# A change to a kernel

A Trainium2 kernel in raw Bass. Each change is traced through the code before it is run; then its result is given, and at the end why.

## The inputs

From the reference program:

~~~python
D_MODEL = 1024
BATCH = 1
SEQ = 256
DEPTH = 1
D_MIX = D_MODEL
D_CONV = D_MIX // 2
D_RET = D_MIX - D_CONV
N_RET_HEADS = 4
RET_HEAD_DIM = D_RET // N_RET_HEADS
CONV_WIDTH = 31
CHUNK = 128
D_FF = ((8 * D_MODEL // 3 + 255) // 256) * 256
D_PLE = 256
ROPE_BASE = 10000.0
EPS = 1e-6
D_IN = 2 * D_CONV + 4 * D_RET
DEPTH_2 = 2
GRID_W = 64
CTX_LEN = 256
N_MIXERS = 2
HEAD_DIM = 64
DA_HEADS = D_MODEL // (2 * HEAD_DIM)
NA_HEADS = D_MODEL // HEAD_DIM
NA_WIN_ROWS = 8
NA_WIN_COLS = 16
D_FF_2 = ((8 * D_MODEL + 3 * 256 - 1) // (3 * 256)) * 256
ROPE_THETA = 10000.0
Q_BLOCK = 128
_drawn_inputs = setup_inputs
def setup_inputs(seed=0):
    out = dict(first_inputs(seed))
    for name, value in second_inputs(seed + 1).items():
        if name != "x":
            out[name + "_2"] = value
    return out
def setup_inputs(seed=0):
    import zlib
    import numpy as np
    out = dict(_drawn_inputs(seed))
    spreads = {}
    factors = {'mix_pre_norm': 4.377,
     'conv_dw_b': 4.599,
     'conv_ln_w': 8.0,
     'conv_ln_b': 8.0,
     'mix_post_norm': 7.416,
     'ffn_pre_norm': 7.502,
     'ffn_post_norm': 8.0,
     'ple_post_norm': 8.0,
     'ada_b_2': 4.408,
     'norm_mix_2': 8.0,
     'norm_ffn_2': 5.067,
     'da_lambda_q1_2': 7.526,
     'da_lambda_k1_2': 8.0,
     'da_subln_2': 8.0,
     'na_rpb_2': 200.0,
     'norm_final_2': 23.274}
    for name, (base, spread) in spreads.items():
        noise = np.random.default_rng([zlib.crc32(name.encode()), seed]).standard_normal(out[name].shape)
        drawn = base * np.exp(spread * noise) if base else spread * noise
        out[name] = __import__('jax').numpy.asarray(drawn.astype(out[name].dtype))
    for name, factor in factors.items():
        out[name] = (out[name] * factor).astype(out[name].dtype)
    return out
~~~

## The kernel

This version passes the check below. Parts that the changes do not touch are left out, as marked.

~~~python
from contextlib import ExitStack
import numpy as np
import concourse.bass as bass
from concourse import mybir
F32 = mybir.dt.float32
F32R = mybir.dt.float32r
BF16 = mybir.dt.bfloat16
ALU = mybir.AluOpType
ACT = mybir.ActivationFunctionType
AX_X = mybir.AxisListType.X
P = 128
D = 1024
KT = D // P
SEQ = 256
NT = 2 * SEQ
FF = 2816
FT = FF // P
EPS = 1e-6
HALF = 4
SLOTS = 4
CONV_W = 31
CONV_T = 4
RET_H = 4
DA_H = 8
NA_H = 16
LAM_INIT = 0.2
NEG = -1.0e37
PHASES = [("in_u", 4), ("in_f", 6), ("in_v", 2), ("out", 4), ("pp", 1), ("gu", 22), ("dn", 12), ("pg", 4)]
for _l in range(2):
    PHASES += [(f"q{_l}", 4), (f"k{_l}", 4), (f"v{_l}", 4), (f"wo{_l}", 4), (f"gu{_l}", 22), (f"dn{_l}", 12)]
class Phase:
    def __init__(self, name, step0, steps, pair0):
        self.name, self.step0, self.steps, self.pair0 = name, step0, steps, pair0
        self.per_pair = 3 if name.startswith("dn") else 1
        self.body = 1 if name == "pp" else 2 * self.per_pair
        self.iters = steps // self.body
        self.pairs = 0 if name == "pp" else steps // self.per_pair
def plan():
    out, step, pair = {}, 0, 0
    for name, steps in PHASES:
        out[name] = ph = Phase(name, step, steps, pair)
        step += steps
        pair += ph.pairs
    return out, step
PH, STEPS = plan()
UNITS = 2 * STEPS
PP0 = 2 * PH["pp"].step0
PP_ROW = 2 * PH["pg"].step0 - 2
PP_BANKS = (0, 1, 0, 7)
RET_BANKS = (0, 1, 0, 1)
Q0, QP0 = 2 * PH["q0"].step0, PH["q0"].pair0
V1 = 2 * PH["v1"].step0
CHUNKS, CHUNK = 4, 6
WOVEN = CHUNK * (CHUNKS - 1)
ATT0 = 3 * DA_H
AHEAD = 4
def chunk_unit(n):
    j, m, half = n // CHUNK, n % CHUNK // 2, n % 2
    return Q0 + 8 * m + 2 * j + half
def set_of(w):
    return 1 if w >= WOVEN and w % 2 else 0
CTX_TILES = (range(0, 3), range(3, 6), range(6, KT))
XL_COUNT = {"m0": 6 * KT, "f0": 8 * KT, "m1": 10 * KT, "f1": 11 * KT}
SPREAD = ["pre1", "post1", "fpre1", "fpost1", "ple1", "m0", "f0", "m1", "f1", "final"]
SUMMED = {"post1": "out", "fpost1": "dn", "ple1": "pg", "f0": "wo0", "m1": "dn0", "f1": "wo1", "final": "dn1"}
NORMS = ["pre1", "c0", "post1", "fpre1", "fpost1", "ple1", "m0", "f0", "m1", "f1", "final"]
PCOLS = [("mix_pre", KT), ("mix_post", KT), ("ffn_pre", KT), ("ffn_post", KT), ("ple_post", KT), ("final", KT),
         ("n_mix", 2 * KT), ("n_ffn", 2 * KT), ("ada_b", 96), ("conv_w", CONV_T * CONV_W), ("conv_b", CONV_T),
         ("ln_w", CONV_T), ("ln_b", CONV_T), ("subln", 1), ("lam", 256)]
PAT = {}
_at = 0
for _n, _w in PCOLS:
    PAT[_n] = (_at, _w)
    _at += _w
NPAR = _at
ADA_UNITS = 6 * D // P
ADA_SLOTS = 4
GU_LOOP = 7
ADA_WOVEN = {"out": (1, 2, 0, 2), "gu": (1, 2, 2, 2 * GU_LOOP), "gx": (3, 4, 2 + 2 * GU_LOOP, 3 * (PH["gu"].iters - GU_LOOP))}
# ... lines 80 to 86 stand in the diff
    ADA_WOVEN[_n] = (_per, _slots, _at, _per * PH[_n].pairs)
    _at += _per * PH[_n].pairs
ADA_EARLY = ADA_WOVEN["gu0"][2]
assert _at == 2 * ADA_UNITS and ADA_EARLY == 5 * KT
def ada_row(a):
    return a + (0 if a < 2 * KT or a >= 5 * KT else KT if a < 4 * KT else -2 * KT)
def section(l, part):
    return KT * ([0, 1, 4, 2, 3, 5][part] if l == 0 else part)
def last_tenant(name, s):
    last = None
    for other, (_, slots, a0, units) in ADA_WOVEN.items():
        if other == name:
            return last
        if s < slots:
            last = max(a for a in range(a0, a0 + units) if (a - a0) % slots == s)
def slot_tenants(name, s):
    n = 0
    for other, (_, slots, _, units) in ADA_WOVEN.items():
        if other == name:
            return n
        n += units // slots if s < slots else 0
def build(nc, wall, wada, cond, xin, pin, par, tab, tab_ret, tab_rope, tab_mask, rpb, out):
    with ExitStack() as ctx:
        sems = {}
        def S(name):
            if name not in sems:
                sems[name] = ctx.enter_context(nc.semaphore(name))
            return sems[name]
        base = nc.sbuf_base
        base = (base + 31) // 32 * 32
        limit = nc.sbuf_usable_end
        arena_bytes = (limit - base) // 32 * 32
        ctx.enter_context(nc.sbuf_tensor("arena", [P, arena_bytes // 4], F32))
        cursor = [base]
        def at(name, shape, offset, dt=F32):
            size = 4 * int(np.prod(shape[1:]))
            assert offset + size <= base + arena_bytes, (name, offset + size - base - arena_bytes)
            return nc.alloc_sbuf_tensor_at(name, shape, dt, offset=offset)
        def sb(name, shape, dt=F32):
            o = cursor[0]
            cursor[0] = (o + 4 * int(np.prod(shape[1:])) + 31) // 32 * 32
            return at(name, shape, o, dt)
        class Region:
            def __init__(self, offset, size):
                self.o, self.end = offset, offset + size
            def take(self, name, shape, dt=F32):
                o = self.o
                self.o = (o + 4 * int(np.prod(shape[1:])) + 31) // 32 * 32
                assert self.o <= self.end, (name, self.o - self.end)
                return at(name, shape, o, dt)
        h = sb("h", [P, KT, NT])
        xs_at = cursor[0]
        xhl = sb("xhl", [P, 2, KT, NT], F32R)
        xh, xl = xhl[:, 0, :, :], xhl[:, 1, :, :]
        y = sb("y", [P, KT, NT])
        y_at = cursor[0] - 4 * KT * NT
        raw = sb("raw", [P, SLOTS, HALF, 256])
        wh = sb("wh", [P, SLOTS, HALF, 256], F32R)
        wl = sb("wl", [P, SLOTS, HALF, 256], F32R)
        rstd_at = cursor[0]
        rstd = sb("rstd", [P, SEQ])
        rcol = sb("rcol", [P, NT // P])
        ones = sb("ones", [P, P])
        ident = sb("ident", [P, P])
        mod = sb("mod", [P, 2, 48, 2])
        gsc = sb("gsc", [P, 2, 2, KT, 2])
        lam4 = sb("lam4", [P, 8])
        eps = sb("eps", [P, 1])
        idle = sb("idle", [P, 1])
        led = sb("led", [P, 2, 2])
        big_at = cursor[0]
        BIG = 4 * FT * NT * 2
        assert big_at + BIG <= base + arena_bytes, big_at + BIG - base - arena_bytes
        prm_at = (big_at + BIG + 31) // 32 * 32
        prm = at("prm", [P, NPAR], prm_at)
        sq = at("sq", [P, KT, NT], xs_at)
        fh = {SEQ: at("fh1", [P, FT, SEQ], big_at, F32R), NT: at("fh2", [P, FT, NT], big_at, F32R)}
        fl = {SEQ: at("fl1", [P, FT, SEQ], big_at + 4 * FT * SEQ, F32R),
              NT: at("fl2", [P, FT, NT], big_at + 4 * FT * NT, F32R)}
        xu = {SEQ: at("xu1", [P, 2, KT, 1, SEQ + 2], big_at + 8 * FT * SEQ, F32R),
              NT: at("xu2", [P, 2, KT, 2, SEQ + 2], big_at + BIG - 8 * KT * (NT + 4), F32R)}
        spread = {SEQ: at("spread1", [P, SEQ], big_at + 8 * FT * SEQ + 8 * KT * (SEQ + 2)),
                  NT: at("spread2", [P, NT], big_at + BIG - 8 * KT * (NT + 4) - 4 * NT)}
        sf = at("sf", [P, 2, 2, NT], y_at)
        sil = at("sil", [P, 2, NT], y_at)
        ft = at("ft", [P, 2, NT], y_at + 8 * NT)
        r = Region(big_at, BIG)
        u = r.take("u", [P, 16, SEQ])
        vb = r.take("vb", [P, 2, 512])
        up = r.take("up", [P, CONV_T, CONV_W - 1 + SEQ])
        cy = r.take("cy", [P, CONV_T, SEQ])
        sw = r.take("sw", [P, 8, SEQ])
        st = r.take("st", [P, RET_H, 384])
        on = r.take("on", [P, 2, RET_H, P])
        dt_ = r.take("dt_", [P, RET_H, 384])
        rcs = r.take("rcs", [P, 2, SEQ])
        ssq = r.take("ssq", [P, 8])
        csb = at("csb", [P, 2, D], big_at + BIG - 8 * D)
        ada = at("ada", [P, ADA_SLOTS, D], big_at + BIG - 8 * D - 4 * D * ADA_SLOTS)
        ada_late = at("ada_late", [P, 2, D], y_at + 8 * D)
        spare = (prm_at + 4 * PAT["lam"][0] + 31) // 32 * 32
        unread = nc.alloc_sbuf_tensor_at("unread", [P, D], BF16, offset=spare)
        assert r.o <= big_at + BIG - 8 * D - 4 * D * ADA_SLOTS and spare + 2 * D <= base + arena_bytes
        mix = at("mix", [P, KT, SEQ], y_at)
        r = Region(big_at + 8 * FT * SEQ, BIG - 8 * FT * SEQ - 4 * D * (ADA_SLOTS + 2))
        ptf = r.take("ptf", [P, 2, SEQ])
        pth = r.take("pth", [P, 2, SEQ], F32R)
        ptl = r.take("ptl", [P, 2, SEQ], F32R)
        ppo = r.take("ppo", [P, KT, SEQ])
        r = Region(big_at, BIG)
        qkp = r.take("qk", [P, KT, 2, NT])
        qk = qkp[:].rearrange("p k m t -> p m k t")
        vv = r.take("vv", [P, 4, D])
        rope = r.take("rope", [P, 2, SEQ])
        qkl_at = r.o
        qkr = r.take("qkr", [P, 2, 2, NT])
        qkl = at("qkl", [P, 2, 2, NT], qkl_at, F32R)
        qkh = r.take("qkh", [P, 2, 2, NT], F32R)
        e2 = r.take("e2", [P, 2, 2, 512])
        pt = r.take("pt", [P, 2, 4, P])
        sm = r.take("sm", [P, 6, 16])
        osq = r.take("osq", [P, 2, P])
        ort = r.take("ort", [P, 4, DA_H])
        assert r.o <= big_at + BIG - 8 * D
        swh = at("sww", [P, KT, 2, SEQ], y_at)
        sww = swh[:].rearrange("p k m t -> p m k t")
        r = Region(big_at, BIG)
        q1 = r.take("q1", [P, KT, SEQ])
        k1 = r.take("k1", [P, KT, NT])
        v1 = r.take("v1", [P, 4, D])
        bias = r.take("bias", [P, 2, NA_H, SEQ])
        pt1 = r.take("pt1", [P, 2, 4, P])
        sm1 = at("sm1", [P, 4, 8], rstd_at)
        qks = r.take("qks", [P, 2, SEQ + NT], F32R)
        qksl = r.take("qksl", [P, 2, SEQ + NT], F32R)
        o1 = at("o1", [P, 2, D], y_at)
        e1 = at("e1", [P, 2, 2, 512], y_at + 8 * D)
        mask = at("mask", [P, SEQ], y_at + 12 * D)
        ps = ctx.enter_context(nc.psum_tensor("ps", [P, 8, 512], F32))
        landed = [S(f"landed{k}") for k in range(SLOTS)]
        hi_ready, lo_ready = S("hi_ready"), S("lo_ready")
        units_done = S("units_done")
        ada_landed = [S(f"ada_landed{k}") for k in range(ADA_SLOTS)]
        ada_used = S("ada_used")
        bank_free = S("bank_free")
        def sums(name):
            return rstd_ps if name == "c0" else sums_ps
        def pair_banks(j, n, wide=False):
            if n == SEQ and wide:
                return ps[:, 2 * j:2 * j + 2, 0:SEQ]
            if n == SEQ:
                return ps[:, j, :].rearrange("p (a b) -> p a b", a=2)
            return ps[:, 2 * j:2 * j + 2, :]
        def tile_bank(j, o, n, wide=False):
            return ps[:, j, o * SEQ:o * SEQ + SEQ] if n == SEQ and not wide else ps[:, 2 * j + o, 0:n]
        rope_ps = ps[:, 4, :].rearrange("p (a b) -> p a b", a=2)
        turned_ps = ps[:, 5, :].rearrange("p (a b) -> p a b", a=2)
        ret_ps = ps[:, 6:8, :]
        c0_acc = y[:, 4, SEQ:NT]
        sq_turned = at("sq_turned", [P, SEQ, KT], y_at)
        pre_acc = (y[:, 5, SEQ:NT], y[:, 6, SEQ:NT])
        def raw_tile(k):
            return ps[:, (2, 3, 5, 6)[k % HALF], 0:SEQ]
        def post_tile(k):
            return ps[:, 5 + k % 4 // 2, k % 2 * SEQ:k % 2 * SEQ + SEQ]
        def late_tile(k):
# ... lines 253 to 255 left out
        def led_before(l):
            return (KT + 1) * sum(f"gu{m}" in LED for m in range(l))
# ... lines 258 to 260 left out
        def ada_slot(name, s):
            return ada_late[:, s, :] if name in ("gu0", "dn0") else ada[:, s, :]
# ... lines 263 to 316 left out
        def _(sp):
# ... lines 318 to 334 left out
            def load_ada(name, i, s, moved=0):
# ... lines 336 to 340 left out
                if name == "gu0" and s == 0:
# ... lines 342 to 347 left out
            def stream(u0, u1, name=None):
# ... lines 349 to 357 left out
                def body(i, moved):
                    for s in range(n):
                        if name == "gu0" and isinstance(i, int):
# ... lines 361 to 364 left out
                        if name == "gu0" and isinstance(i, int):
                            turn = (((), (), (0, 1), (2, 3)), ((), (0, 1), (), (2, 3)))[i][s]
                        elif name == "gu0":
# ... lines 368 to 385 left out
                else:
                    if name == "gu0":
# ... lines 388 to 407 left out
            sp.dma_start(csb[:], bass.AP(cond.tensor, 0, [[0, P], [D, 2], [1, D]])).then_inc(S("cond_in"), 16)
# ... lines 409 to 426 left out
            for name in ("gu", "dn", "gu0", "dn0"):
                if name == "gu0":
# ... lines 429 to 558 left out
        def _(act):
# ... lines 560 to 587 left out
            def root(name, n, t0=0):
                act.wait_ge(S("sum_ready"), NORMS.index(name) + 1)
                nc.scalar.activation(rcol[:, t0 // P:n // P], sums(name)[:, t0 // P:n // P], ACT.Sqrt, scale=1.0 / D,
# ... lines 591 to 798 left out
            def gate_up(ph, n, f0):
                def first_led():
# ... lines 801 to 815 left out
                    if ph.name == "gu0":
                        condition_to(csb_late)
                def body(i, ahead=0, first=0):
                    for j in range(first, 2):
# ... lines 820 to 824 left out
                        if split:
# ... lines 826 to 828 left out
                            act.wait_ge(S(f"joined_{ph.name}"), i * 2 + (j + 1 - (ph.name in LED)))
# ... lines 830 to 836 left out
                if ph.name in LED:
                    first_led()
                    body(0, 2, 1)
                else:
                    if ph.name == "gu1":
                        second_step(ph)
                    if ph.name != "gu0":
# ... lines 844 to 872 left out
            for l in range(2):
# ... lines 874 to 985 left out
                led_ahead = f"gu{l}" in LED
# ... lines 987 to 989 left out
                if led_ahead:
                    u_ = 2 * (PH["gu1"].step0 + 2)
# ... lines 992 to 997 left out
                if l == 0 and not led_ahead:
                    for half in range(2):
# ... lines 1000 to 1002 left out
                        u_ = 2 * (PH["gu0"].step0 + 1) + half
# ... lines 1004 to 1007 left out
        def _(pe):
# ... lines 1009 to 1037 left out
            def features(ph, n, a=xh, b=xl, ktiles=KT, fresh=None, wide=False, within=None, first=0):
                led = ph.name in LED
# ... lines 1040 to 1331 left out
            for l in range(2):
# ... lines 1333 to 1503 left out
                if f"gu{l}" in LED:
# ... lines 1505 to 1513 left out
        def _(dve):
# ... lines 1515 to 1589 left out
            def condition(name, i, j, rows=None):
# ... lines 1591 to 1593 left out
                late = name in ("gu0", "dn0")
# ... lines 1595 to 1721 left out
            def gate_up(ph, n, f0):
                def first_led():
                    dve.wait_ge(S("f_lo"), f0 + 1)
                    dve.wait_ge(S("spread_kept"), 2 if n == SEQ and "gu0" in LED else 1)
                    for c in range(n // SEQ):
                        dve.wait_ge(S("led_bias"), (2 if n == SEQ and "gu0" in LED else 0) + c + 1)
# ... lines 1728 to 1741 left out
                def body(i, j0=0):
                    for j in range(j0, 2):
# ... lines 1744 to 1748 left out
                        if ph.name in JOINED:
                            dve.wait_ge(S(f"small_{ph.name}"), i * 2 + (j + 1 - (ph.name in LED)))
# ... lines 1751 to 1760 left out
                if ph.name in LED:
# ... lines 1762 to 1913 left out
            for l in range(2):
# ... lines 1915 to 2062 left out
                take_gated(PH[f"wo{l}"], n, l, 0, f"f{l}", f"gu{l}" in LED)
                recip(f"f{l}", n)
                modulate(l, 1, n, late_tile if l and "gu1" in LED else None)
# ... lines 2066 to 2079 left out
def gate_up_tiles(g, u):
    both = np.stack([g.reshape(D, FT, P), u.reshape(D, FT, P)], axis=2)
    return tiles_of(both.reshape(D, 2 * FF))
def down_tiles(w):
    padded = np.zeros((3 * 1024, D), w.dtype)
# ... lines 2085 to 2114 left out
def axial_order():
    one = np.concatenate([np.arange(0, 16), np.arange(32, 48), np.arange(16, 32), np.arange(48, 64)])
    return (np.arange(0, D, 64)[:, None] + one[None, :]).ravel()
def kernel(**inputs):
# ... lines 2119 to 2127 left out
    for l in range(2):
        qkv = g["da_wqkv_2" if l == 0 else "na_wqkv_2"][0]
        q, k, v = qkv[:, :D], qkv[:, D:2 * D], qkv[:, 2 * D:]
# ... lines 2131 to 2136 left out
    wada = g["ada_w_2"].transpose(0, 2, 1).reshape(2 * ADA_UNITS, P, D)
# ... lines 2138 to 2162 left out
    return np.ascontiguousarray(got.transpose(2, 1, 0).reshape(1, SEQ, D))
~~~

## The check

Each version is built for the chip and then run in the instruction-level simulator with its race detector on. The run must end, and the outputs must be finite and agree with the reference within bounds. A version can fail by a data race, a semaphore race, a deadlock, NaN or inf, wrong values, a read of memory that it has not written, or a refusal by the build. The simulator fills memory that was never written with NaN and refuses most reads of bytes that still belong to an earlier tile. The race detector takes semaphore waits and drains, with what follows from them, as order. Queue order serves between TensorE's matmuls and transposes, except in the row-tile case below; on another engine it does not order a compute instruction's write after an earlier compute instruction's read, whatever the distance. It also counts as data races, when nothing orders them, two engines on one PSUM bank and 32-partition quadrant, reads included; two matmuls from different row tiles of one tiling mode into one bank and quadrant; and two Pool instructions in which different Q7 cores both read or both write the same 16 partitions, the cores being counted from each operand's start partition. A wait on an engine's compute instruction covers its earlier compute instructions. Most reads of SBUF or PSUM bytes last written under another tensor's name are refused, padding included.

## Change 1, to the kernel above

~~~diff
--- before.py
+++ after.py
@@ -80,7 +80,7 @@
 OUT = (1, 3, 0, 2, 4, 5, 6, 7)
 GX_ROWS = ((0, 1), (2,))
 JOINED = ('gu1',)
-LED = ("gu1",)
+LED = ("gu0",)
 IN_U = (0, 1, 4, 5, 2, 3, 6, 7)
 _at = sum(ADA_WOVEN["gx"][2:])
 for _n, _per, _slots in (("dn", 3, 3), ("gu0", 2, 2), ("dn0", 3, 2)):
~~~

### Trace

1. The diff has one hunk. `LED = ("gu1",)` becomes `LED = ("gu0",)`. `JOINED = ('gu1',)` stays. Every test of `ph.name in LED`, `f"gu{l}" in LED`, `"gu0" in LED` and `"gu1" in LED` changes value, on ACT, TensorE and DVE. Touched: semaphores `spread_kept`, `led_bias`, `joined_gu1`, `small_gu1`, the offset from `led_before`, the tiles `xu`/`spread`, the weight slots `raw`/`wh`/`wl`, and the choice of `late_tile`.

2. Unit numbers. `plan()` sums steps: in_u 4, in_f 6, in_v 2, out 4, pp 1, gu 22, dn 12, pg 4 give 55, so q0 starts at step 55. q0, k0, v0, wo0 add 16, so gu0 has step0 = 71, and dn0 starts at 93. Layer 1's q1 starts at 105, and gu1 has step0 = 121. In units, gu0 begins at 142 and gu1 at 242, out of `UNITS = 2 * STEPS` with STEPS = 155.

3. `led_before(l)` counts led phases below l, times KT+1 = 9. Before: l=0 gives 0, l=1 gives 0. After: l=0 gives 0, l=1 gives 9. This is the right direction for counts that layer 0 now raises by nine. Its users are left out, so it cannot be closed further.

4. Does DVE's `first_led` wait for counts that exist for gu0? gu0 works on both token halves (`take_gated(... n ...)`; the tables hold both SEQ and NT versions). With n = NT = 512, `spread_kept` is waited to 1, and `led_bias` to 0+c+1 for c = 0, 1, so 1 and 2. The alternative `2 if n == SEQ and "gu0" in LED` applies only to a gu1 that leads too. These thresholds are consistent with gu0 leading first. The increments are left out.

5. The joined waits of gu1. ACT: `i * 2 + (j + 1 - (ph.name in LED))`. With gu1 not led, i=0, j=0 gives 1, j=1 gives 2; i=5, j=1 gives 12; the last i=10, j=1 gives 22. DVE's wait on `small_gu1` uses the same expression. Eleven iterations (22 steps, body 2) make 22 pairs, so the last threshold fits the pair count. ACT then takes `second_step(ph)` for gu1; its body is left out.

6. `modulate(l, 1, n, late_tile if l and "gu1" in LED else None)` now passes None for both layers. For l=0 it was None before as well, so gu0's led form gets no late tile, and gu1 loses one. Nothing printed makes this a failure.

7. Storage of the led operands at NT. `xu[NT]` takes 8*8*516 = 33024 bytes at the end of BIG, and `spread[NT]` the 2048 bytes below. `csb` and `ada` also sit at the end of BIG, but `ada_slot` sends gu0 and dn0 to `ada_late`, and `condition_to(csb_late)` is printed for gu0. Whether every earlier reader of `csb` has finished is decided in omitted lines.

8. ACT's lead-in in the layer loop. `led_ahead = f"gu{l}" in LED` is now true at l=0 and false at l=1. The block reads `if led_ahead:` then `u_ = 2 * (PH["gu1"].step0 + 2)`. The name gu1 is fixed, not `f"gu{l}"`. At l=0 this gives u_ = 2*(121+2) = 246, while the led gu0 needs 2*(71+2) = 146. Is the difference harmless? The slot agrees: 246 % 4 = 2 and 146 % 4 = 2. A count per slot would differ: 246//4 = 61 against 146//4 = 36, so a `landed` count by unit would be 25 loads ahead.

9. What does u_ do? The sibling branch `if l == 0 and not led_ahead:` sets `u_ = 2 * (PH["gu0"].step0 + 1) + half`, naming units prepared early, and the led path then calls `body(0, 2, 1)` with ahead=2. So u_ evidently names a weight unit taken ahead of the loop. The using lines 992 to 997 are left out; a unit's preparation has to follow its arrival in `raw`.

10. Consequence at l=0. ACT would wait for unit 246's arrival before gu0's units 146 and 147 are prepared. There are only `SLOTS = 4` slots, so SP cannot run 100 units ahead of consumption; `units_done` must advance through gu0, dn0 and layer 1's projections first. Those need ACT's later work. ACT waits on SP, SP on Pool, Pool on ACT: a closed cycle.

11. Weighing: the counts in steps 4 and 5 hold, while the unit number in step 8 is wrong by 100 for the only layer that now enters that block. If u_ served only as a slot index it would be harmless, since the slots agree; as a threshold it stops the kernel. The forecast is a deadlock in layer 0 before gu0, with a race in the shifted led storage as the lesser possibility.

Verdict before the run: it deadlocks (chance of passing: 7 in 100).

### Result

The version read memory that it had not written, or went out of bounds.

~~~text
RuntimeError: Attempt to read data for sbuf tensor csb_88 (id: 46) accessed memory that's potentially conflicting with
  - xu2_72 (line 124, 
~~~

## Trying a fix

The message names a read of `csb_88` (id 46) on bytes that conflict with `xu2_72`; line 124 belongs to `xu2_72`, and the text is cut there. `csb` fills the last 8*1024 = 8192 bytes of BIG. `xu2` fills the last 8*8*516 = 33024, so it covers `csb` whole. With `gu0` in `LED`, the two-half tensor is used for the first time, and likely written before `condition_to(csb_late)` in ACT's `first_led` reads `csb`. Step 7 left that order open. The repair must keep `csb` until its copy. The copy's order sits in left-out lines, so placement is mended: both led tensors move down by BIG // 2. The same slip, a led path that serves only layer 1, may stand in `u_`, which names `gu1` in layer 0; it gets `gu{l}`.

~~~diff
--- before.py
+++ after.py
@@ -165,7 +165,7 @@
               NT: at("fl2", [P, FT, NT], big_at + 4 * FT * NT, F32R)}
         xu = {SEQ: at("xu1", [P, 2, KT, 1, SEQ + 2], big_at + 8 * FT * SEQ, F32R),
-              NT: at("xu2", [P, 2, KT, 2, SEQ + 2], big_at + BIG - 8 * KT * (NT + 4), F32R)}
+              NT: at("xu2", [P, 2, KT, 2, SEQ + 2], big_at + BIG // 2 - 8 * KT * (NT + 4), F32R)}
         spread = {SEQ: at("spread1", [P, SEQ], big_at + 8 * FT * SEQ + 8 * KT * (SEQ + 2)),
-                  NT: at("spread2", [P, NT], big_at + BIG - 8 * KT * (NT + 4) - 4 * NT)}
+                  NT: at("spread2", [P, NT], big_at + BIG // 2 - 8 * KT * (NT + 4) - 4 * NT)}
         sf = at("sf", [P, 2, 2, NT], y_at)
         sil = at("sil", [P, 2, NT], y_at)
@@ -989,5 +989,5 @@
                 stream_summed(PH[f"wo{l}"], f"f{l}", n, h, (lambda p: unscaled_high(l, n, p)) if led_ahead else None)
                 if led_ahead:
-                    u_ = 2 * (PH["gu1"].step0 + 2)
+                    u_ = 2 * (PH[f"gu{l}"].step0 + 2)
                     between = {7: keep_spread}
                     if l:
~~~

The led tensors now occupy bytes 9984 to 45056 of BIG, while `csb` starts at 81920, so the overlap is gone. In `fh2` they begin inside tile 4, exactly as they did in `fl2`, so the first four feature tiles stay clear. The new ground held `qk` and `vv`, whose readers likely finish before `xu2` is written. The risk is a left-out count or unit number that still assumes `gu1` leads, which keeps the odds under even. Chance of passing: 42 in 100.

The patched version passed the check.

The run confirms that the patch cures the refused read; the patched version was not run on a chip. It adds no wait and keeps `gu0` led. No run tested the `u_` hunk alone, so it is not shown that "the same slip" was a fault. That `condition_to(csb_late)` is the late reader, and that `qk` and `vv` are finished with by then, are guesses at left-out lines. The second is consistent with the pass.

## Why change 1 failed

The rule that decides the case is the check's refusal of bytes last written under another tensor's name. Before the change the shared bytes did no harm: the only led phase had SEQ columns and used `xu1`, so the NT form stood idle. After the change `xu2` is written while `csb` has still to be read. The message names the two tensors; the lines that write `xu2` and read `csb` are left out, and `condition_to(csb_late)` is only the likely reader. A chip would be harmed as well (not run): by the code's addresses, and by the order of write and read that the refusal shows, the conditioning values are replaced before they are read.

The trace in hindsight. Step 7 held the overlap and let it go. It placed both tensors at the end of BIG, then left the matter to whether "every earlier reader of `csb` has finished". It never subtracted the offsets, and it quoted `condition_to(csb_late)` without asking what that call takes its data from at `gu0`. The assert `r.o <= big_at + BIG - 8 * D` after layer 0's attention tiles also shows those bytes being kept through that stage.

Steps 8 to 10 took the fixed `PH["gu1"].step0` as a threshold and built a deadlock on it. The run ended in a refused read instead. The patched version changes that line too, so its pass does not tell whether the line did harm. Step 9's "evidently" was not shown by any printed use of `u_`. Step 1 also overstated the reach of the change: `ph.name in LED` changes value only for `gu0` and `gu1`. Step 11 ranked a deadlock first and called the storage clash a race, where the check refuses the read outright.

To carry over. When a flag brings an idle tile into use at a fixed offset, compare its byte range with that of every other tile. Where two ranges overlap, every read of what the other tile already holds in the shared bytes must be ordered before the new tile's first write to those bytes.
